# A change to a kernel

A Trainium2 kernel in Tile. Each change is traced through the code before it is run; then its result is given, and at the end why.

## The inputs

From the reference program:

~~~python
D_MODEL = 1024
BATCH = 1
SEQ = 1024
DEPTH = 2
N_MIXERS = 2
GRID_W = 64
EPS = 1e-6
ATT_HEADS = 8
ATT_KV_HEADS = 2
ATT_HEAD_DIM = 128
ATT_GROUP = ATT_HEADS // ATT_KV_HEADS
ATT_Q_BLOCK = 128
ROPE_THETA = 10000.0
ATT_Q_W = ATT_HEADS * ATT_HEAD_DIM
ATT_KV_W = ATT_KV_HEADS * ATT_HEAD_DIM
ATT_IN_W = 2 * ATT_Q_W + 2 * ATT_KV_W
GDN_QK_HEADS = 8
GDN_V_HEADS = 16
GDN_DK = 128
GDN_DV = 128
GDN_CONV = 5
GDN_CHUNK = 64
GDN_QK_W = GDN_QK_HEADS * GDN_DK
GDN_V_W = GDN_V_HEADS * GDN_DV
GDN_CONV_W = 2 * GDN_QK_W + GDN_V_W
GDN_IN_W = GDN_CONV_W + GDN_V_W + 4 * GDN_V_HEADS
D_FF = 2816
FFN_CONV = 3
kernel_name = "hybrid_axial_gqa_gated_deltanet_convffn_encoder"
_drawn_inputs = setup_inputs
def setup_inputs(seed: int = 0) -> dict:
    key = jax.random.key(seed)
    ks = jax.random.split(key, 24)
    n_attn = (DEPTH + N_MIXERS - 1) // N_MIXERS
    n_gdn = DEPTH // N_MIXERS
    f32 = jnp.float32
    def w(k, shape, fan_in):
        return jax.random.normal(k, shape, f32) * (fan_in ** -0.5)
    def gain(k, shape):
        return 1.0 + 0.02 * jax.random.normal(k, shape, f32)
    a_log = jnp.log(jax.random.uniform(ks[12], (n_gdn, 2, GDN_V_HEADS), f32, 1.0, 16.0))
    dt = jnp.exp(jax.random.uniform(ks[13], (n_gdn, 2, GDN_V_HEADS), f32,
                                    float(np.log(1e-3)), float(np.log(1e-1))))
    dt_bias = dt + jnp.log(-jnp.expm1(-dt))
    return {
        "x": jax.random.normal(ks[0], (BATCH, SEQ, D_MODEL), f32),
        "norm_mix": gain(ks[1], (DEPTH, D_MODEL)),
        "norm_ffn": gain(ks[2], (DEPTH, D_MODEL)),
        "norm_final": gain(ks[3], (D_MODEL,)),
        "attn_w_in": w(ks[4], (n_attn, D_MODEL, ATT_IN_W), D_MODEL),
        "attn_q_norm": gain(ks[5], (n_attn, ATT_HEAD_DIM)),
        "attn_k_norm": gain(ks[6], (n_attn, ATT_HEAD_DIM)),
        "attn_w_out": w(ks[7], (n_attn, ATT_Q_W, D_MODEL), ATT_Q_W),
        "gdn_w_in": w(ks[8], (n_gdn, D_MODEL, GDN_IN_W), D_MODEL),
        "gdn_conv_w": w(ks[9], (n_gdn, GDN_CONV, GDN_CONV_W), GDN_CONV),
        "gdn_conv_b": 0.02 * jax.random.normal(ks[10], (n_gdn, GDN_CONV_W), f32),
        "gdn_a_log": a_log,
        "gdn_dt_bias": dt_bias,
        "gdn_o_norm": gain(ks[14], (n_gdn, GDN_DV)),
        "gdn_w_out": w(ks[15], (n_gdn, GDN_V_W, D_MODEL), GDN_V_W),
        "ffn_w_up": w(ks[16], (DEPTH, D_MODEL, 2 * D_FF), D_MODEL),
        "ffn_conv_w": w(ks[17], (DEPTH, FFN_CONV, 2 * D_FF), FFN_CONV),
        "ffn_conv_b": 0.02 * jax.random.normal(ks[18], (DEPTH, 2 * D_FF), f32),
        "ffn_w_down": w(ks[19], (DEPTH, D_FF, D_MODEL), D_FF),
    }
def setup_inputs(seed=0):
    import zlib
    import numpy as np
    out = dict(_drawn_inputs(seed))
    spreads = {}
    factors = {'norm_mix': 3.372,
     'norm_final': 9.017,
     'attn_q_norm': 8.0,
     'attn_k_norm': 8.0,
     'gdn_conv_b': 3.17,
     'gdn_o_norm': 16.215,
     'norm_ffn': 4.991,
     'ffn_conv_b': 5.049}
    for name, (base, spread) in spreads.items():
        noise = np.random.default_rng([zlib.crc32(name.encode()), seed]).standard_normal(out[name].shape)
        drawn = base * np.exp(spread * noise) if base else spread * noise
        out[name] = __import__('jax').numpy.asarray(drawn.astype(out[name].dtype))
    for name, factor in factors.items():
        out[name] = (out[name] * factor).astype(out[name].dtype)
    return out
~~~

## The kernel

This version passes the check below. Parts that the changes do not touch are left out, as marked.

~~~python
from contextlib import ExitStack, contextmanager
from functools import partial
import numpy as np
import concourse.bass as bass
import concourse.tile as tile
from concourse import mybir
from concourse.bass_utils import run_bass_kernel_spmd
F32 = mybir.dt.float32
F32R = mybir.dt.float32r
F16 = mybir.dt.float16
AF = mybir.ActivationFunctionType
ALU = mybir.AluOpType
AX = mybir.AxisListType
PSUM = bass.MemoryType.PSUM
DRAM = bass.MemoryType.DRAM
P = 128
S = 1024
D = 1024
KT = D // P
NC = S // P
# ... lines 21 to 27 stand in the diff
HALVES = (slice(0, H2), slice(H2, S))
PARTS = (slice(0, H2), slice(H2, H2 + 2 * P), slice(H2 + 2 * P, S))
Q32 = [slice(32 * i, 32 * i + 32) for i in range(4)]
def flat(t):
    return t.rearrange("p a b -> p (a b)")
class Trunk:
    def __init__(self, ctx, tc, ap):
        self.tc, self.nc, self.ap = tc, tc.nc, ap
        nc = self.nc
        pool = lambda **k: ctx.enter_context(tc.tile_pool(reuse_waits="tile", **k))
        tc.cur_priority += 1000000
        self.const = pool(name="const", bufs=1)
        self.dram = pool(name="dram", bufs=1, space=DRAM)
        self.mm = pool(name="mm", bufs=2, space=PSUM)
        self.ring = "sp"
        self.wp = pool(name="wp", bufs=3)
        self.bp = pool(name="base", bufs=1)
        self.ones = self.const.tile([P, 1], F32, name="ones")
        nc.vector.memset(self.ones, 1.0)
        self.ident = self.load("ident", [P, P])
        self.power = self.const.tile([P, 16], F32, name="power")
        nc.vector.memset(self.power, -0.5)
        self.gain_mix = self.load("norm_mix", [P, 2, KT])
        self.gain_ffn = self.load("norm_ffn", [P, 2, KT])
        self.gain_final = self.load("norm_final", [P, KT])
    def load(self, name, shape, pool=None, src=None, bufs=None):
        t = (pool or self.const).tile(list(shape), F32, name=name, bufs=bufs)
        self.nc.sync.dma_start(out=t, in_=self.ap[name] if src is None else src)
        return t
    def base(self, i, dtype=F32R):
        return self.bp.tile([P, S], dtype, name=f"base{i}")
    def big(self):
        return self.mm.tile([P, S], F32, name="mm")
    def bank(self):
        return getattr(self, self.ring).tile([P, H2], F32, name=self.ring)
# ... lines 63 to 69 left out
    def banks(self, **bufs):
        ctx = ExitStack()
        for n, b in bufs.items():
            setattr(self, n, ctx.enter_context(self.tc.tile_pool(reuse_waits="tile", name=n, bufs=b, space=PSUM)))
        return ctx
    def spill(self, name, src, shape=(P, S)):
        t = self.dram.tile(list(shape), F32, name=name)
        self.nc.sync.dma_start(out=t, in_=src)
        return t
    def spill_h(self, name, parts=HALVES):
        t = [self.dram.tile([P, S], F32, name=f"{name}{k}") for k in range(KT)]
# ... lines 81 to 84 left out
    def split(self, src, hi, lo, engine=None):
        self.nc.scalar.copy(out=hi, in_=src)
        (engine or self.nc.vector).tensor_tensor(out=lo, in0=src, in1=hi.bitcast(F32), op=ALU.subtract)
    def weights(self, src, raws=None):
        kt, n = src.shape[1], src.shape[2]
        step = H2 // n
        out = []
        for k in range(0, kt, step):
            c = min(step, kt - k)
            raw = (raws or self.wp).tile([P, H2], F32, name="w_raw", bufs=RAWS if raws else 2)[:, :c * n]
            hi, lo = (t[:, :c * n] for t in self.pair(self.wp, "w", H2))
            self.nc.sync.dma_start(out=raw, in_=src[:, k:k + c].rearrange("p k n -> p (k n)"))
            self.split(raw, hi, lo)
            out += [(hi[:, i * n:(i + 1) * n], lo[:, i * n:(i + 1) * n]) for i in range(c)]
        return out
    def dense(self, acc, w, ys, halves=HALVES, first=True, last=True):
        n = len(ys)
        one = len(halves) == 1
        for k, ((hi, lo), (yh, yl)) in enumerate(zip(w, ys)):
            for t, (a, y) in enumerate(((hi, yh), (hi, yl), (lo, yh))):
                for hs in halves:
                    self.nc.tensor.matmul(acc if one else acc[:, hs], lhsT=a, rhs=y[:, hs],
                                          start=(first and k + t == 0), stop=(last and k == n - 1 and t == 2))
# ... lines 108 to 110 left out
    def pair(self, pool, tag="y", w=S):
        return (pool.tile([P, w], F32R, name=tag + "h"), pool.tile([P, w], F32R, name=tag + "l"))
# ... lines 113 to 129 left out
    def squares(self, x, cs, k):
        nc = self.nc
        if k == 0:
            nc.scalar.activation(out=self.ssq[:, cs], in_=x, func=AF.Square)
        else:
            sq = self.sqp.tile([P, H2], F32, name="sq", bufs=2)[:, :cs.stop - cs.start]
            nc.scalar.activation(out=sq, in_=x, func=AF.Square)
            nc.vector.tensor_tensor(out=self.ssq[:, cs], in0=self.ssq[:, cs], in1=sq, op=ALU.add)
# ... lines 138 to 145 left out
    def norm(self, h, gain, ys=None, out=None, between=None, tmp=None):
        nc = self.nc
        for i, hs in enumerate(HALVES):
            if i and between:
                between()
            with self.ahead(1 - i):
                if i and between:
                    accs = self.bank(), self.bank()
                else:
                    acc = self.big()
                    accs = [acc[:, b] for b in HALVES]
# ... lines 157 to 164 left out
    def rope(self, acc, gain, swap_gain, sq, tmp):
        nc = self.nc
        raw = tmp.tile([P, S], F32, name="t")
        sw = tmp.tile([P, S], F32, name="t")
        nc.scalar.copy(out=raw, in_=acc)
# ... lines 170 to 176 left out
    def attention(self):
        nc, tc, ap = self.nc, self.tc, self.ap
        w = ap["attn_in"]
        with ExitStack() as ctx, ExitStack() as right:
            kv = right.enter_context(tc.tile_pool(reuse_waits="tile", name="kv", bufs=1, side="right"))
            tmp = right.enter_context(tc.tile_pool(reuse_waits="tile", name="tmp", bufs=5, side="right"))
# ... lines 183 to 188 left out
            qd, gd = [], []
            with tc.tile_pool(reuse_waits="tile", name="yp", bufs=KT) as yp, tc.tile_pool(reuse_waits="tile", name="rp", bufs=1) as rp:
# ... lines 191 to 200 left out
                ys = [self.pair(yp) for _ in range(KT)]
# ... lines 202 to 211 left out
                def keys(j, r, sq):
# ... lines 213 to 216 left out
                    for i, hs in enumerate(HALVES):
                        bc = self.spread(rk[:, 4 * i:4 * i + 4])
                        nc.vector.tensor_tensor(out=r[:, hs], in0=r[:, hs], in1=bc, op=ALU.mult)
                    self.split(r, *kp)
                    ks.append(kp)
                def queries(h, acc):
                    sq = tmp.tile([P, S], F32, name="t")
                    r = self.rope(acc, gains[:, 0:1], gains[:, 1:2], sq, tmp)
                    tot = self.bank()
# ... lines 226 to 229 left out
                def gate(h, acc):
                    sg = tmp.tile([P, S], F32, name="t")
                    nc.scalar.activation(out=sg, in_=acc, func=AF.Sigmoid)
                    gd.append(self.spill(f"gd{h}", sg))
                for j in range(2):
                    self.half_dense(acc[j], w[NH + j], ys, 1)
                first = turned(0, acc[0])
                accs = [self.bank() for _ in range(4)]
                for k in range(0, KT, 2):
                    for (hi, lo), (yh, yl) in zip(self.weights(ap["attn_v"][:, k:k + 2]), ys[k:k + 2]):
                        for i in range(NC):
                            for n, (a, b) in enumerate(((yh, hi), (yl, hi), (yh, lo))):
                                nc.tensor.matmul(accs[i // 2][:, i % 2 * 256:(i % 2 + 1) * 256],
                                                 lhsT=a[:, i * P:(i + 1) * P], rhs=b, start=(yh is ys[0][0] and i % 2 + n == 0),
                                                 stop=(yh is ys[-1][0] and i % 2 == 1 and n == 2))
                for i in range(4):
                    self.split(accs[i], flat(vh[:, 2 * i:2 * i + 2]), flat(vl[:, 2 * i:2 * i + 2]))
                keys(*first)
                last = lambda: keys(*turned(1, acc[1]))
                for h in range(NH):
                    q = proj(h)
                    last()
                    last = partial(queries, h, q)
                acc = proj(NH + 2)
                last()
                heads = Heads(self, qd, gd, ks, vh, vl, scale, tmp)
                heads.first()
# ... lines 257 to 259 left out
            olo = ctx.enter_context(tc.tile_pool(reuse_waits="tile", name="olo", bufs=1))
            with tc.tile_pool(reuse_waits="tile", name="qp", bufs=2) as qp, tc.tile_pool(reuse_waits="tile", name="pt", bufs=4) as ptp:
                ys = heads.run(olo, qp, ptp)
            right.close()
            self.out_proj(lambda m: ap["attn_out"][m], ys, lambda m: ap["xT"][m])
    def out_proj(self, w, ys, res):
        self.open_operands()
        self.open_h()
        with self.tc.tile_pool(reuse_waits="tile", name="ot", bufs=2) as ot:
            for cs in PARTS:
                n = cs.stop - cs.start
                for m0 in (0, 4):
                    accs = [self.bank()[:, :n] for _ in range(4)]
                    for k0, k1 in ((0, 4), (4, KT)) if cs.start + m0 == 0 else ((0, KT),):
                        for m in range(m0, m0 + 4):
                            wm = self.weights(w(m)[:, k0:k1], ot)
                            self.dense(accs[m - m0], wm, ys[k0:k1], [cs], first=(k0 == 0), last=(k1 == KT))
                            if k1 == KT:
                                r = ot.tile([P, H2], F32, name="res")[:, :n]
                                self.nc.sync.dma_start(out=r, in_=res(m)[:, cs])
                                self.nc.vector.tensor_tensor(out=self.h[m][:, cs], in0=accs[m - m0], in1=r, op=ALU.add)
                                self.squares(self.h[m][:, cs], cs, m)
    def open_operands(self):
        self.ops = ExitStack()
# ... lines 284 to 319 stand in the diff
        w = self.weights(ap["gdn_ab"])
        for hs in HALVES:
            acc = self.bank()[:64]
            self.dense(acc, w, ys, [hs])
            nc.scalar.copy(out=rows[:, hs], in_=acc)
        acc = self.bank()
        for n in range(NC):
            nc.tensor.transpose(out=acc[:, n * 64:(n + 1) * 64], in_=rows[:, n * P:(n + 1) * P],
                                identity=self.ident[:64, :64])
        ab = acc.rearrange("p (n d a j v) -> p d a j n v", n=NC, d=2, a=2, v=2)
        heads = lambda t: t.rearrange("p (j n v) -> p j n v", j=8, n=NC)
        every = lambda t: t.rearrange("p (j v) -> p j v", v=2).unsqueeze(2).broadcast_to([P, 8, NC, 2])
        dtb = self.load("dtb", [P, 2, 16], dp, ap["gdn_dt"].partition_broadcast(P))
        alog = self.load("alog", [P, 2, 16], dp, ap["gdn_alog"].partition_broadcast(P))
        tri = dp.tile([P, 4, P], F32, name="pr", bufs=6)[:, :2]
        nc.sync.dma_start(out=tri, in_=ap["tri"])
# ... lines 336 to 339 left out
        for d in range(2):
            nc.vector.tensor_tensor(out=heads(x[:, 0, d]), in0=ab[:, d, 0], in1=every(dtb[:, d]), op=ALU.add)
# ... lines 342 to 344 left out
        t = [flat(work()) for _ in range(4)]
        nc.vector.scalar_tensor_tensor(out=t[0], in0=xf, scalar=-1.0, in1=xf, op0=ALU.mult, op1=ALU.max)
        nc.scalar.activation(out=t[0], in_=t[0], func=AF.Exp, scale=-1.0)
        nc.vector.tensor_scalar(out=t[1], in0=t[0], scalar1=1.0, scalar2=None, op0=ALU.add)
        nc.scalar.activation(out=t[2], in_=t[1], func=AF.Ln)
        nc.vector.tensor_scalar(out=t[3], in0=t[1], scalar1=-1.0, scalar2=None, op0=ALU.add)
        nc.vector.tensor_tensor(out=t[0], in0=t[0], in1=t[3], op=ALU.subtract)
        nc.vector.reciprocal(out=t[1], in_=t[1])
        nc.vector.tensor_tensor(out=t[0], in0=t[0], in1=t[1], op=ALU.mult)
        nc.vector.tensor_tensor(out=t[0], in0=t[0], in1=t[2], op=ALU.add)
        nc.vector.scalar_tensor_tensor(out=sp.rearrange("p a d m -> p (a d m)"), in0=xf, scalar=0.0, in1=t[0],
                                       op0=ALU.max, op1=ALU.add)
# ... lines 357 to 360 left out
        acc = self.bank()
# ... lines 362 to 370 left out
        nc.vector.scalar_tensor_tensor(out=flat(self.ebias), in0=sp[:, 1].rearrange("p d m -> p (d m)"),
                                       scalar=-1.0, in1=flat(gc), op0=ALU.mult, op1=ALU.subtract)
        nc.scalar.activation(out=flat(self.egl), in_=tot, func=AF.Exp)
        nc.vector.tensor_tensor(out=t[0][:, :2 * P], in0=tot, in1=flat(self.ebias), op=ALU.add)
        nc.scalar.activation(out=flat(self.yds), in_=t[0][:, :2 * P], func=AF.Exp)
        rows = self.bank()
# ... lines 377 to 379 left out
        nc.scalar.copy(out=flat(rs), in_=rows[:, :2 * P])
        self.grow = self.dram.tile([2, P, P], F32, name="grow")
# ... lines 382 to 392 left out
    def gdn_in(self, j, ys, tmp, dp, begun=None):
# ... lines 394 to 401 left out
        def put(i, t):
            nc.sync.dma_start(out=pk[:, :, i].rearrange("n p c -> p n c"), in_=t.rearrange("p (n c) -> p n c", n=NC))
# ... lines 404 to 461 left out
    def decay(self, j, d, kks, qks, dp):
        nc = self.nc
        ah, al, prs = {}, {}, {}
        for i in (range(4) if d == 0 else range(3, -1, -1)):
# ... lines 466 to 468 left out
            m0 = 16 * j + 4 * i
# ... lines 470 to 484 left out
    def delta_buffers(self, dp):
# ... lines 486 to 494 left out
        half = {}
        for n, w in (("mask4", P), ("id32", 32), ("ident", P)):
            t = self.load(n, [P, w], dp) if n != "ident" else self.ident
            half[n] = dp.tile([P, w], F16, name=n + "_16", bufs=1)
# ... lines 499 to 503 left out
    def inverse(self, d, ah, al, dp):
        nc = self.nc
        ax, bx, t0, w0 = (self.zb[n] for n in ("ax", "bx", "t0", "w0"))
        up = [(Q32[i], Q32[i + 1]) for i in (0, 2)]
# ... lines 508 to 554 left out
        acc = packed()
# ... lines 556 to 561 left out
        acc = packed()
# ... lines 563 to 569 left out
        for h in range(2):
            ms = range(8 * h, 8 * h + 8)
# ... lines 572 to 583 left out
        for h in (range(4) if d == 0 else range(3, -1, -1)):
            ms = range(4 * h, 4 * h + 4)
# ... lines 586 to 683 left out
    def gdn(self):
        nc, tc, ap = self.nc, self.tc, self.ap
        self.pk, self.rq, self.zd, self.od = [], [], {}, []
        with ExitStack() as left, ExitStack() as right:
# ... lines 688 to 691 left out
            yp = yps.enter_context(tc.tile_pool(reuse_waits="tile", name="yp", bufs=KT))
            ys = self.halved_rows(yp)
            xd = self.spill_h("xd")
# ... lines 695 to 700 left out
            dp = right.enter_context(tc.tile_pool(reuse_waits="tile", name="dp", bufs=1, side="right"))
            tmp = right.enter_context(tc.tile_pool(reuse_waits="tile", name="tmp", bufs=3, side="right"))
# ... lines 703 to 707 left out
            for j in range(8):
                if j < 7:
                    grams[j + 1] = self.gdn_in(j + 1, ys, tmp, dp)
                if j == 6:
                    yps.close()
                    oy, st = (left.enter_context(tc.tile_pool(reuse_waits="tile", name=n, bufs=b))
# ... lines 714 to 734 left out
            os = self.split_rows(self.od[8:], oy, HALVES, lambda: self.wp.tile([P, H2], F32, name="w_raw", bufs=2))
# ... lines 736 to 750 left out
    def open_h(self):
        self.hp = ExitStack()
        hp = self.hp.enter_context(self.tc.tile_pool(reuse_waits="tile", name="hp", bufs=1, side="right"))
        self.h = [hp.tile([P, S], F32, name=f"h{k}") for k in range(KT)]
        self.open_squares(hp)
    def run(self, out, start, stop):
        nc, tc = self.nc, self.tc
        self.psum = self.banks(sp=4)
        if start > 0:
            if start % 2:
                self.open_operands()
            self.open_h()
            for k in range(KT):
                nc.sync.dma_start(out=self.h[k], in_=self.ap["xT"][k])
                for i, hs in enumerate(HALVES):
                    self.squares(self.h[k][:, hs], hs, k)
        stages = [self.attention, lambda: self.ffn_layer(0), self.gdn, lambda: self.ffn_layer(1)]
        for f in stages[start:stop]:
            f()
        if stop == 5:
            self.norm(self.h, self.gain_final,
                      out=lambda k, i, y: nc.sync.dma_start(out=out[k][:, HALVES[i]], in_=y))
        else:
            for k in range(KT):
                nc.sync.dma_start(out=out[k], in_=self.h[k])
        self.hp.close()
        if stop % 2 and stop < 5:
            self.ops.close()
        self.psum.close()
class UpProjection:
    def __init__(self, trunk, layer, us, gp):
        self.t, self.nc, self.us, self.gp, self.b = trunk, trunk.nc, us, gp, trunk.b
        self.w = trunk.ap["ffn_up"][layer]
        for n, i in (("t4", 0), ("22", 4)):
            self.b[n] = [[t[:, hs] for hs in HALVES] for t in (trunk.base(i + k) for k in range(4))]
        self.b["t3"] = [trunk.pair(us, f"t3{k}", H2) for k in range(4)]
        self.cw = trunk.load("ffn_cw", [P, 2 * NFF, 4], us, trunk.ap["ffn_cw"][layer], bufs=1)
        self.started = []
    def src(self, f, r, k):
        return self.w[r * NFF + f][:, 4 * k:4 * k + 4]
    def tokens(self, gain):
        t, nc, h = self.t, self.nc, self.t.h
        n = [0]
        def engine():
            n[0] += 1
            return nc.vector if n[0] % 3 else nc.gpsimd
        def sub(x, z, out):
            engine().tensor_tensor(out=out, in0=x, in1=z, op=ALU.subtract)
        def put(name, k, xs, x):
            hi, lo = self.b[name][k]
            t.split(x, hi[:, xs], lo[:, xs], engine())
        with t.ahead(1):
            acc = t.big()
            bc = t.scales(HALVES[0], *(acc[:, b] for b in HALVES))
        for k in range(KT):
            x = h[k][:, HALVES[0]]
            t.scaled(x, x, gain[:, k:k + 1], bc)
            put("11" if k < 4 else "21", k % 4, slice(0, H2), x)
        ys = []
        for part, cs in enumerate(PARTS[1:]):
            xs = slice(cs.start - H2, cs.stop - H2)
            y = [[h[k][:, xs], h[k][:, cs]] for k in range(KT)]
            ys.append((xs, y))
            acc = t.bank() if part else t.big()
            with t.ahead(2):
                bc = t.scales(cs, acc[:, :2 * P], acc[:, H2 - 2 * P:H2] if part else acc[:, H2:H2 + 2 * P])
            if part == 1:
                with t.ahead(1):
                    self.start(2)
            for k in range(4):
                t.scaled(y[k][1], y[k][1], gain[:, k:k + 1], bc)
                sub(y[k][1], y[k][0], y[k][0])
                put("t1", k, xs, y[k][0])
            for k in range(4):
                t.scaled(y[k + 4][1], y[k + 4][1], gain[:, k + 4:k + 5], bc)
                sub(y[k + 4][1], y[k][0], y[k][0])
                put("t2", k, xs, y[k][0])
        for xs, y in ys:
            for k in range(4):
                sub(y[k + 4][1], y[k][1], y[k][1])
                put("t3", k, xs, y[k][1])
            for k in range(4):
                sub(y[k + 4][0], y[k][0], y[k + 4][0])
                put("t4", k, xs, y[k + 4][0])
                put("22", k, xs, y[k + 4][1])
    def start(self, n):
        for _ in range(n):
            p1, p25, ua = self.begin()
            for k, (acc, name) in enumerate(((p1, "11"), (p25[:, HALVES[0]], "21"))):
                self.t.dense(acc, self.t.weights(self.src(len(self.started), 0, k)), self.b[name], [slice(0, H2)])
            self.nc.scalar.copy(out=ua[:, HALVES[0]], in_=p1)
            self.started.append((p25, ua))
    def begin(self):
        return self.t.bank(), self.t.big(), self.us.tile([P, S], F32, name="ua", bufs=2)
    def operands(self, f):
# ... lines 846 to 852 stand in the diff
                x = slot(f"a{r}{k}")
                nc.sync.dma_start(out=x, in_=self.src(f, r, k).rearrange("p k n -> p (k n)"))
                raw.append(x)
        a11, a12, a21, a22 = raw
        s = [slot("s") for _ in range(4)]
        for i, (x, z, op, e) in enumerate(((a21, a22, ALU.add, nc.gpsimd), (s[0], a11, ALU.subtract, nc.vector),
                                           (a11, a21, ALU.subtract, nc.gpsimd), (a12, s[1], ALU.subtract, nc.vector))):
            e.tensor_tensor(out=s[i], in0=x, in1=z, op=op)
        return {"p1": (a11, "11"), "p2": (a12, "21"), "p5": (s[0], "t1"), "p6": (s[1], "t2"), "p7": (s[2], "t3"),
                "p4": (a22, "t4"), "p3": (s[3], "22")}
    def product(self, acc, ops, name):
        x, col = ops[name]
        hi, lo = self.t.pair(self.t.wp, "w", H2)
        self.t.split(x, hi, lo, self.nc.gpsimd if name in ("p6", "p4") else self.nc.vector)
# ... lines 867 to 873 stand in the diff
            nc.vector.tensor_tensor(out=out, in0=acc, in1=x, op=ALU.add)
        for f in range(NFF):
            early = f < len(self.started)
            with t.ahead(early):
                ops = self.operands(f)
            if early:
                p25, ua = self.started[f]
            else:
                p1, p25, ua = self.begin()
                nc.scalar.copy(out=ua[:, HALVES[0]], in_=self.product(p1, ops, "p1"))
                self.product(p25[:, HALVES[0]], ops, "p2")
            p2, p5 = (p25[:, hs] for hs in HALVES)
            ub = up.tile([P, S], F32, name="ub", bufs=2)
            u2 = self.us.tile([P, H2], F32, name="u2", bufs=1)
            (ua0, ua1), (ub0, ub1) = ([u[:, hs] for hs in HALVES] for u in (ua, ub))
            with t.ahead(early):
                self.product(p5, ops, "p5")
                p6 = self.product(t.bank(), ops, "p6")
            add(u2, ua0, p6)
            add(ua0, ua0, p2)
            add(ua1, u2, p5)
            add(ub1, u2, self.product(t.bank(), ops, "p7"))
            add(ub0, ub1, self.product(t.bank(), ops, "p4"))
# ... lines 897 to 904 stand in the diff
                nc.vector.scalar_tensor_tensor(out=c[:, :S - 1], in0=u[:, 1:], scalar=cw[:, i, 2:3],
                                               in1=c[:, :S - 1], op0=ALU.mult, op1=ALU.add)
# ... lines 907 to 936 stand in the diff
    def __getitem__(self, idx):
        i = idx[1].start // H2
        return self.tiles[i][:, idx[1].start - i * H2:idx[1].stop - i * H2]
class Heads:
    def __init__(self, trunk, qd, gd, ks, vh, vl, scale, tmp):
        self.t, self.nc = trunk, trunk.nc
        self.qd, self.gd, self.ks, self.vh, self.vl, self.scale, self.tmp = qd, gd, ks, vh, vl, scale, tmp
        self.groups = [(h, i) for h in range(NH) for i in range(2)]
        self.qs, self.sgs, self.ps, self.accs, self.waiting, self.ys = {}, {}, {0: []}, {}, [], []
    def queries(self, g, pair):
        h, half = self.groups[g]
        q = self.tmp.tile([P, S], F32, name="t")[:, :H2]
        self.nc.sync.dma_start(out=q, in_=self.qd[h][:, HALVES[half]])
        self.qs[g] = pair
        self.t.split(q, *pair)
    def gate(self, g):
        h, half = self.groups[g]
        self.sgs[g] = self.tmp.tile([P, H2], F32, name="sg", bufs=3)
        self.nc.sync.dma_start(out=self.sgs[g], in_=self.gd[h][:, HALVES[half]])
    def first(self):
        self.queries(0, [self.t.base(k)[:, :H2] for k in (2, 3)])
        for i in range(4):
            self.scores(0, self.t.base(4 + i, F32))
    def scores(self, g, p):
        nc = self.nc
        h, half = self.groups[g]
# ... lines 963 to 966 left out
        acc = self.t.big()
        tok = slice(i * P, (i + 1) * P)
        for n, (a, b) in enumerate(((qh, kh), (qh, kl), (ql, kh))):
            for s in HALVES:
                nc.tensor.matmul(acc[:, s], lhsT=a[:, tok], rhs=b[:, s], start=n == 0, stop=n == 2)
        i += 4 * half
# ... lines 973 to 980 left out
    def weigh(self):
        nc = self.nc
        g, j, (ph, pl) = self.waiting.pop(0)
        h, half = self.groups[g]
        if j == 0:
            self.accs[g] = self.t.bank()
        vc = slice(h // 4 * P, (h // 4 + 1) * P)
        for n, (a, b) in enumerate(((self.vh, ph), (self.vh, pl), (self.vl, ph))):
            nc.tensor.matmul(self.accs[g], lhsT=a[:, j, vc], rhs=b, start=(j + n == 0), stop=(j == NC - 1 and n == 2))
        if j == NC - 1:
            hs = HALVES[half]
            hi, lo = (y[:, hs] for y in self.ys[h])
            og = self.tmp.tile([P, S], F32, name="t")[:, :H2]
            nc.vector.tensor_tensor(out=og, in0=self.accs.pop(g), in1=self.sgs.pop(g), op=ALU.mult)
            self.t.split(og, hi, lo)
    def run(self, olo, qp, ptp):
        nc, t = self.nc, self.t
        self.ys = [(t.base(h), olo.tile([P, S], F32R, name=f"ol{h}")) for h in range(NH)]
        self.gate(0)
        for g, (h, half) in enumerate(self.groups):
            if g + 1 < len(self.groups):
                self.queries(g + 1, t.pair(qp, "q", H2))
                self.gate(g + 1)
            self.ps[g + 1] = []
            for j in range(NC):
                if g + 1 < len(self.groups) and j % 2 == 0:
                    self.scores(g + 1, qp.tile([P, S], F32, name="p", bufs=8))
                pt = t.bank()
                for i in range(4):
                    nc.tensor.transpose(out=pt[:, i * P:(i + 1) * P], in_=self.ps[g][i][:, j * P:(j + 1) * P],
                                        identity=t.ident)
                self.waiting.append((g, j, t.pair(ptp, "p", H2)))
                t.split(pt, *self.waiting[-1][2])
                if len(self.waiting) > LAG:
                    self.weigh()
            del self.ps[g]
        while self.waiting:
            self.weigh()
        return self.ys
def tiles(w, kt):
    k, n = w.shape
    return np.ascontiguousarray(w.reshape(k // P, P, n // P, P).transpose(2, 1, 0, 3))
def lanes(v):
    v = v.reshape(v.shape[:-1] + (-1, P))
    return np.ascontiguousarray(np.moveaxis(v, -1, 0))
def arrays(i):
    a = {}
    a["xT"] = np.ascontiguousarray(i["x"][0].T).reshape(KT, P, S)
    a["ident"] = np.eye(P, dtype=np.float32)
    a["norm_ffn"] = lanes(i["norm_ffn"])
# ... lines 1031 to 1037 stand in the diff
    a["attn_v"] = np.ascontiguousarray(w[:, 10 * P:12 * P].reshape(KT, P, 256).transpose(1, 0, 2))
    a["attn_out"] = tiles(i["attn_w_out"][0], KT)
    sw = np.arange(P).reshape(4, 32)[[1, 0, 3, 2]].reshape(-1)
    qg, kg = i["attn_q_norm"][0], i["attn_k_norm"][0]
    a["attn_gain"] = np.ascontiguousarray(np.stack([qg, qg[sw], kg, kg[sw]], 1))
    a["cos"], a["sin"] = rope_tables()
    a["norm_final"] = lanes(i["norm_final"])
    w = i["gdn_w_in"][0]
    a["gdn_in"] = tiles(w[:, :48 * P], KT)
    a["gdn_ab"] = np.ascontiguousarray(w[:, 48 * P:].reshape(KT, P, 64).transpose(1, 0, 2))
    a["gdn_out"] = tiles(i["gdn_w_out"][0], 16)
    cwb = np.concatenate([i["gdn_conv_w"][0], i["gdn_conv_b"]], 0)
    a["gdn_cw"] = np.ascontiguousarray(lanes(cwb).transpose(0, 2, 1))
    a["gdn_dt"] = i["gdn_dt_bias"][0]
    a["gdn_alog"] = i["gdn_a_log"][0]
    a["gdn_gain"] = i["gdn_o_norm"][0].reshape(P, 1)
    a.update(delta_constants())
    return a
def delta_constants():
    f = np.float32
    r = np.arange(P)
    le = r[:, None] <= r[None, :]
    a = {"tri": np.ascontiguousarray(np.stack([le, le.T], 1).astype(f))}
    a["maskneg"] = np.ascontiguousarray(np.where(np.stack([le, le.T], 1), 0.0, -1e30).astype(f))
    a["negoff"] = (np.eye(P) - 1).astype(f)
    a["mask4"] = (r[:, None] // 4 == r[None, :] // 4).astype(f)
    row, col = r[:, None] % 32, np.arange(32)[None, :]
# ... lines 1065 to 1069 left out
    lv = np.stack([np.stack([m(b) for b in (4, 8, 16)], 1) for m in (lower, upper)], 1)
    a["lvl"] = np.ascontiguousarray(lv.astype(f))
    return a
def rope_tables():
    f = np.float32
    inv = f(10000.0) ** (-(np.arange(32, dtype=f) * f(2.0) / f(64)))
    row = np.repeat(np.arange(16), 64).astype(f)
    col = np.tile(np.arange(64), 16).astype(f)
    ang = np.concatenate([inv[:, None] * row, inv[:, None] * col]).astype(f)
    c, s = np.cos(ang), np.sin(ang)
    cos = np.concatenate([c[:32], c[:32], c[32:], c[32:]])
    sin = np.concatenate([-s[:32], s[:32], -s[32:], s[32:]])
    return cos.astype(f), sin.astype(f)
def build(nc, arrs, start=0, stop=5):
    ap = {n: nc.dram_tensor(f"in_{n}_dram", v.shape, mybir.dt.from_np(v.dtype), kind="ExternalInput").ap()
          for n, v in arrs.items()}
    out = nc.dram_tensor("out_0_dram", (KT, P, S), F32, kind="ExternalOutput").ap()
    with tile.TileContext(nc) as tc, ExitStack() as ctx:
        Trunk(ctx, tc, ap).run(out, start, stop)
def kernel(**inputs):
    import concourse.bacc as bacc
    arrs = arrays({n: np.asarray(v) for n, v in inputs.items()})
# ... lines 1092 to 1095 left out
    return np.ascontiguousarray(got.reshape(D, S).T).reshape(1, S, D)
~~~

## The check

Each version is built for the chip and then run in the instruction-level simulator with its race detector on. The run must end, and the outputs must be finite and agree with the reference within bounds. A version can fail by a data race, a semaphore race, a deadlock, NaN or inf, wrong values, a read of memory that it has not written, or a refusal by the build. The simulator fills memory that was never written with NaN and refuses most reads of bytes that still belong to an earlier tile. Tile gives a tile its slot at its first write; tiles of one tag take their slots in the order in which the code first writes them, while other ready work may be reordered; a deadlock over slots is found when the kernel is built.

## Change 1, to the kernel above

~~~diff
--- before.py
+++ after.py
@@ -21,7 +21,8 @@
 NH = 8
 EPS = 1e-6
 NFF = 22
-G_FIRST, G_MORE = 6, 21
+NP = NFF // 2
+G_FIRST = 5
 LAG = 2
 RAWS = 7
 H2 = S // 2
@@ -284,36 +285,19 @@
         pool = self.ops.enter_context(self.tc.tile_pool(reuse_waits="tile", name="ops", bufs=1, side="right"))
         self.b = {n: [self.pair(pool, f"{n}{k}", H2) for k in range(4)] for n in ("11", "21", "t1", "t2")}
     def ffn_layer(self, layer):
-        nc, tc, ap = self.nc, self.tc, self.ap
-        gd = [self.dram.tile([P, S], F32, name=f"g{layer}_{f}") for f in range(NFF)]
+        tc = self.tc
         xd = self.spill_h(f"xf{layer}_", PARTS)
         with ExitStack() as ctx:
-            gs = GatedRows(self, gd, ctx)
+            down = DownProjection(self, layer, xd, ctx)
             with tc.tile_pool(reuse_waits="tile", name="us", bufs=1) as us:
-                up = UpProjection(self, layer, us, gs.gp)
+                up = UpProjection(self, layer, us, down.gp)
                 up.tokens(self.gain_ffn[:, layer])
                 self.hp.close()
                 with tc.tile_pool(reuse_waits="tile", name="up", bufs=2) as pool:
-                    up.run(pool, gs)
+                    up.run(pool, down)
             self.ops.close()
             self.open_h()
-            gs.more()
-            self.ffn_down(layer, gs, xd)
-    def ffn_down(self, layer, gs, xd):
-        nc, ap = self.nc, self.ap
-        for i, hs in enumerate(HALVES):
-            g = gs.half(i)
-            for m0 in (0, 4):
-                accs = [self.bank() for _ in range(4)]
-                for k0, k1 in (((0, 4), (4, 8), (8, 12), (12, 16), (16, NFF)) if m0 == 0 else ((0, NFF),)):
-                    for m in range(4):
-                        w = self.weights(ap["ffn_down"][layer, m0 + m][:, k0:k1])
-                        self.dense(accs[m], w, g[k0:k1], [slice(0, H2)], first=(k0 == 0), last=(k1 == NFF))
-                        if k1 == NFF:
-                            r = gs.raw()
-                            nc.sync.dma_start(out=r, in_=xd[m0 + m][:, hs])
-                            nc.vector.tensor_tensor(out=self.h[m0 + m][:, hs], in0=accs[m], in1=r, op=ALU.add)
-                            self.squares(self.h[m0 + m][:, hs], hs, m0 + m)
+            down.run()
     def gates(self, ys, dp, tmp):
         nc, ap = self.nc, self.ap
         rows = tmp.tile([P, S], F32, name="t")[:64]
@@ -846,7 +830,7 @@
         nc, raw = self.nc, []
         slot = lambda n: self.up.tile([P, H2], F32, name=n, bufs=2 if n[0] == "a" else 3)
         if f < 2:
-            free = iter([self.gp.tile([P, H2], F32, name=n) for n in 3 * ("gh", "gl")])
+            free = iter([self.gp.tile([P, H2], F32, name=n) for n in (3 - f) * ("gh", "gl")])
             slot = lambda n, up=slot: next(free, None) or up(n)
         for r in range(2):
             for k in range(2):
@@ -867,7 +851,7 @@
         w = [(hi[:, k * P:(k + 1) * P], lo[:, k * P:(k + 1) * P]) for k in range(4)]
         self.t.dense(acc, w, self.b[col], [slice(0, H2)])
         return acc
-    def run(self, up, gs):
+    def run(self, up, down):
         t, nc = self.t, self.nc
         self.up, cw = up, self.cw
         def add(out, x, acc):
@@ -897,8 +881,8 @@
             add(ub1, ub1, p5)
             add(ua1, ua1, self.product(t.bank(), ops, "p3"))
             ts = []
-            for u, i in ((ua, f), (ub, NFF + f)):
-                c = up.tile([P, S], F32, name="t", bufs=2)
+            for u, i, n in ((ua, f, 2), (ub, NFF + f, 1)):
+                c = up.tile([P, S], F32, name=f"t{n}", bufs=n)
                 nc.scalar.activation(out=c, in_=u, func=AF.Identity, scale=cw[:, i, 1:2], bias=cw[:, i, 3:4])
                 nc.vector.scalar_tensor_tensor(out=c[:, 1:], in0=u[:, :S - 1], scalar=cw[:, i, 0:1],
                                                in1=c[:, 1:], op0=ALU.mult, op1=ALU.add)
@@ -907,30 +891,128 @@
                 ts.append(c)
             nc.scalar.activation(out=ts[0], in_=ts[0], func=AF.Silu)
             nc.vector.tensor_tensor(out=ts[0], in0=ts[0], in1=ts[1], op=ALU.mult)
-            nc.sync.dma_start(out=gs.gd[f], in_=ts[0])
+            down.take(f, ts[0], up)
             if f == NFF - 4:
-                gs.prefetch()
-class GatedRows:
-    def __init__(self, trunk, gd, ctx):
-        self.t, self.gd, self.ctx = trunk, gd, ctx
-        self.gp = ctx.enter_context(trunk.tc.tile_pool(reuse_waits="tile", name="gp", bufs=G_FIRST))
-        self.rp = ctx.enter_context(trunk.tc.tile_pool(reuse_waits="tile", name="rp", bufs=2))
+                down.prefetch()
+class DownProjection:
+    def __init__(self, trunk, layer, xd, ctx):
+        self.t, self.nc, self.xd, self.ctx = trunk, trunk.nc, xd, ctx
+        self.w = trunk.ap["ffn_down"][layer]
+        self.gd = {n: [trunk.dram.tile([P, H2], F32, name=f"g{layer}_{n}_{p}") for p in range(NP)]
+                   for n in ("11", "21", "22", "t1", "t2", "t3", "t4")}
+        pool = lambda **k: ctx.enter_context(trunk.tc.tile_pool(reuse_waits="tile", **k))
+        self.gp = pool(name="gp", bufs=G_FIRST)
+        self.rp = pool(name="rp", bufs=2)
+    def take(self, f, g, pool):
+        nc = self.nc
+        put = lambda n, x: nc.sync.dma_start(out=self.gd[n][f // 2], in_=x)
+        sub = lambda out, x, z: nc.gpsimd.tensor_tensor(out=out, in0=x, in1=z, op=ALU.subtract)
+        g0, g1 = (g[:, hs] for hs in HALVES)
+        if f % 2 == 0:
+            put("11", g0)
+            self.even = g0, g1
+            return
+        b11, b12 = self.even
+        put("21", g0)
+        put("22", g1)
+        t3 = pool.tile([P, H2], F32, name="t3", bufs=1)
+        sub(b11, b12, b11)
+        put("t1", b11)
+        sub(t3, g1, b12)
+        put("t3", t3)
+        sub(b12, g1, b11)
+        put("t2", b12)
+        sub(g0, g0, b12)
+        put("t4", g0)
     def prefetch(self):
-        self.ready = [self.get(f, 0, self.gp) for f in range(G_FIRST)]
+        self.ready = [self.tokens("11", p) for p in range(G_FIRST)]
     def raw(self):
         return self.rp.tile([P, H2], F32, name="raw")
-    def get(self, f, i, pool):
+    def tokens(self, name, p, pair=None):
         r = self.raw()
-        self.t.nc.sync.dma_start(out=r, in_=self.gd[f][:, HALVES[i]])
-        p = self.t.pair(pool, "g", H2)
-        self.t.split(r, *p)
-        return p
-    def more(self):
-        self.gm = self.ctx.enter_context(self.t.tc.tile_pool(reuse_waits="tile", name="gm", bufs=G_MORE))
-    def half(self, i):
-        pools = [self.gp] * G_FIRST + [self.gm] * (NFF - G_FIRST)
-        out = self.ready if i == 0 else []
-        return out + [self.get(f, i, pools[f]) for f in range(len(out), NFF)]
+        self.nc.sync.dma_start(out=r, in_=self.gd[name][p])
+        pair = pair or self.t.pair(self.gp, "g", H2)
+        self.t.split(r, *pair)
+        return pair
+    def load(self, x, i, j, p):
+        self.nc.sync.dma_start(out=x, in_=self.w[(2 * p + j) * P:(2 * p + j + 1) * P, i * H2:(i + 1) * H2])
+        return x
+    def run(self):
+        t, nc = self.t, self.nc
+        gm = self.ctx.enter_context(t.tc.tile_pool(reuse_waits="tile", name="gm", bufs=1))
+        slot = lambda n, dtype=F32: [gm.tile([P, H2], dtype, name=f"{n}_{p}") for p in range(NP)]
+        base = [t.base(i, F32)[:, hs] for i in range(8) for hs in HALVES]
+        u, a12 = base[:4], base[4:4 + NP]
+        a11, a21, a22, s = (slot(n) for n in ("a11", "a21", "a22", "s"))
+        h = lambda m, i: t.h[m][:, HALVES[i]]
+        def weights(p, x, pair=None):
+            pair = pair or t.pair(t.wp, "w", H2)
+            t.split(x, *pair)
+            return pair
+        def product(name, x, ms=range(4), ys=None, keep=None):
+            acc = t.big()
+            accs = [acc[:, HALVES[0]], acc[:, HALVES[1]], t.bank(), t.bank()][:len(ms)]
+            for p in range(NP):
+                w = x(p)
+                y = ys(p) if ys else self.tokens(name, p)
+                for acc, m in zip(accs, ms):
+                    t.dense(acc, [[a[:, m * P:(m + 1) * P] for a in w]], [y], [slice(0, H2)],
+                            first=p == 0, last=p == NP - 1)
+            return list(zip(ms, accs))
+        def residual(m, i):
+            r = self.raw()
+            nc.sync.dma_start(out=r, in_=self.xd[m][:, HALVES[i]])
+            return r
+        def add(out, x, z, engine=nc.vector):
+            engine.tensor_tensor(out=out, in0=x, in1=z, op=ALU.add)
+        def sub(out, x, z, engine=nc.vector):
+            engine.tensor_tensor(out=out, in0=x, in1=z, op=ALU.subtract)
+            return out
+        def done(m, i, first):
+            t.squares(h(m, i), HALVES[i], 0 if first else 1)
+        def w1(p):
+            raw = t.wp.tile([P, H2], F32, name="w_raw", bufs=2)
+            return weights(p, self.load(raw, 0, 0, p))
+        for m, acc in product("11", w1, ys=lambda p: self.ready[p] if p < G_FIRST else self.tokens("11", p)):
+            nc.scalar.copy(out=u[m], in_=acc)
+            add(h(m, 0), acc, residual(m, 0))
+        for m, acc in product("21", lambda p: weights(p, self.load(a12[p], 0, 1, p))):
+            add(h(m, 0), acc, h(m, 0))
+            done(m, 0, m == 0)
+        def w5(p):
+            for j, a in enumerate((a21, a22)):
+                self.load(a[p], 1, j, p)
+            add(s[p], a21[p], a22[p], nc.gpsimd)
+            return weights(p, s[p])
+        for m, acc in product("t1", w5):
+            for k in (m, 4 + m):
+                add(h(k, 1), acc, residual(k, 1))
+        def w6(p):
+            self.load(a11[p], 0, 0, p)
+            sub(s[p], s[p], a11[p], nc.gpsimd)
+            return weights(p, s[p])
+        for m, acc in product("t2", w6):
+            add(u[m], acc, u[m])
+            add(h(m, 1), h(m, 1), u[m], nc.gpsimd)
+        for m, acc in product("t3", lambda p: weights(p, sub(a21[p], a11[p], a21[p], nc.gpsimd))):
+            add(u[m], acc, u[m])
+            add(h(4 + m, 1), h(4 + m, 1), u[m], nc.gpsimd)
+            done(4 + m, 1, m == 0)
+            r = residual(4 + m, 0)
+            add(h(4 + m, 0), r, u[m], nc.gpsimd)
+        for m, acc in product("t4", lambda p: weights(p, a22[p])):
+            add(h(4 + m, 0), acc, h(4 + m, 0))
+            done(4 + m, 0, False)
+        for p in range(NP):
+            sub(a12[p], a12[p], s[p], nc.gpsimd)
+        sides = [list(zip(*(slot(n, F32R) for n in names))) for names in (("a11", "a21"), ("s", "a22"))]
+        for p in range(NP):
+            weights(p, a12[p], sides[0][p])
+            self.tokens("22", p, sides[1][p])
+        for ms in ((0, 1, 2), (3,)):
+            for m, acc in product("22", lambda p: sides[0][p], ms, lambda p: sides[1][p]):
+                add(h(m, 1), acc, h(m, 1))
+                done(m, 1, False)
 class Halved:
     def __init__(self, *tiles):
         self.tiles = tiles
@@ -1031,7 +1113,7 @@
     cwb = np.concatenate([i["ffn_conv_w"], i["ffn_conv_b"][:, None]], 1)
     a["ffn_cw"] = np.ascontiguousarray(lanes(cwb).transpose(1, 0, 3, 2))
     a["ffn_up"] = np.stack([tiles(w, KT) for w in i["ffn_w_up"]])
-    a["ffn_down"] = np.stack([tiles(w, NFF) for w in i["ffn_w_down"]])
+    a["ffn_down"] = i["ffn_w_down"]
     a["norm_mix"] = lanes(i["norm_mix"])
     w = i["attn_w_in"][0]
     a["attn_in"] = tiles(np.concatenate([w[:, :10 * P], w[:, 12 * P:]], 1), KT)
~~~

### Trace

1. Hunks in order.
- Constants: `NP` = 11, `G_FIRST` 6 to 5, `G_MORE` gone.
- `ffn_layer`/`ffn_down`: `GatedRows` gives way to `DownProjection`; `down.run()` follows `open_h()`.
- `operands`: `(3 - f) * ("gh", "gl")` borrows from `gp`.
- `UpProjection.run`: tag "t" becomes "t2" (2 slots) and "t1" (1 slot); the `gd[f]` store becomes `down.take`.
- `DownProjection`: seven DRAM families of [128, 512], pools `gp`, `rp`, `gm`, base tiles, and PSUM tags "mm" and "sp".
- Host: `ffn_down` is passed untiled.

2. Do the borrowed slots in `operands` fit? At f=0 six tiles are taken (3 gh, 3 gl), covering four raws plus s0 and s1. At f=1 four tiles are taken (2 gh, 2 gl), covering the raws. Total 5 and 5, equal to `G_FIRST`. "s" has 3 slots: f0 writes s2 and s3; f1 s0 takes the third; f1 s1 waits for f0 s2 (freed after p7's split); f1 s2 waits for f0 s3 (after p3); f1 s3 waits for f1 s0 (after p5's split and s1). Could this close a cycle? Nothing in f0's p7 or p3 waits on an f1 tile, and p5 of f1 needs only s0. A steady trip, f≥2, has the same form with s3 waiting on s0. No cycle is present.

3. `take`, pair f=0, 1. Even: `put("11", g0)` stores B11 and `self.even` keeps both halves of the "t2" tile. Odd: "21" and "22" are stored; `sub(b11, b12, b11)` gives T1=B12-B11; `sub(t3, g1, b12)` gives T3=B22-B12; `sub(b12, g1, b11)` gives T2=B22-T1; `sub(g0, g0, b12)` gives B21-T2. Each overwrite follows a DMA or a read of the same bytes, which Tile tracks as WAR. T3 reads b12 before T2 replaces it. Two "t2" slots hold f and f+1; f+2 waits for the even tile's last store, "t2", issued in f+1's `take`. Last pair f=20, 21 writes index 10. No missing entry among 7×11. GpSimd sees only SBUF here.

4. Prefetch at f=18 reads "11" for p=0..4, written at f=0, 2, 4, 6, 8. The five pairs use `gp`, whose borrowed tiles died with f=0 and 1. In `run`, `tokens("11", 5)` waits for ready[0], freed by the first trip's matmuls. Order holds.

5. Space while `up` is open, in bytes, printed tags only. const 768; `wp` 4096+12288=16384; base 32768; `gp` 5·2·2048=20480; `rp` 4096; `ops` 65536; `us` 16384+704+8192+2048=27328; `up`: a 16384, s 6144, ub 8192, t2 8192, t1 4096, t3 2048=45056. Sum 212416. The Trainium skill, on SBUF, gives about 208 KiB usable, about 212,800. The old sum was 210368. About 400 bytes remain, so an unseen const or `wp` tag of more than that would be refused. `ssq` and `sq` appear to belong to `open_squares(hp)`, closed by `self.hp.close()` before `up` opens; its body is left out. The printed lines fit.

6. Space in `down.run`. `gm` holds 4 names × 11 × 2048 = 90112; with `gp` 20480 it is 110592. Before: 21·2·2048=86016 plus 24576 = 110592. Equal. `sides` reuses the same tag names with bufs 1, so adds nothing.

7. Weights and shapes. `load` takes rows (2p+j)·128 and 512 columns of [2816, 1024]; p=10, j=1 ends at row 2816, in bounds. `a[:, m*P:(m+1)*P]` is [128,128] of the pair. `dense` gets one weight pair, one token pair and one half, so `acc` is used whole; start is at p=0,t=0 and stop at p=10,t=2. Operands are F32R written by `split`, as elsewhere.

8. PSUM. Each product takes one "mm" tile (two banks) and two "sp" banks: four accumulators, one 512-wide fp32 bank each. The zero region of a starting matmul is its whole 2 KiB bank, per the Trainium skill's PSUM rules; no two groups share one. Is an unwritten bank harmful? For `ms=(0,1,2)` one `t.bank()` goes unused, for `(3,)` two do. A slot comes only at a first write, so they hold none.

9. Algebra. `w5`: s=a21+a22=S1. `w6`: s=S1-a11=S2. t3: a21=a11-a21=S3. Last: a12=A12-S2=S4.
u=P1; t2 makes u=P1+P6, and h(m,1)=x+P5+u; t3 makes u+=P7, h(4+m,1)=x+P5+u, h(4+m,0)=x+u; t4 adds A22(B21-T2), i.e. the right sign; "22" adds S4·B22 to h(m,1). h(m,0)=x+P1+P2. All four blocks are the Winograd sums.

10. First writes. h(m,0) at "11"; h(0..7,1) at "t1" through `for k in (m, 4 + m)`; h(4+m,0) at t3, before t4 reads it. u is written by `nc.scalar.copy(out=u[m], in_=acc)`. a12 is loaded in "21" and used at the end; base indices 4..14 fit in 16 halves, and base7's second half is never touched. a11 is loaded in `w6`, ahead of the t3 subtraction.

11. Squares. Half 0 starts with `done(m, 0, m == 0)` at m=0 of "21", then seven adds (three there, four at t4). Half 1 starts at m=0 of t3, with three there and four in "22". Each m appears once, after its final h value.

12. Second generation slots. `sides` writes a11/a21 and s/a22. The old a11 is last read in t3's subtraction, a21 in t3's split, a22 in t4's split, s in `sub(a12[p], a12[p], s[p]`. All precede in program order, so releases come before the new writes without a cycle. Both "22" passes read those same pairs.

13. `raw` has two slots: order is tokens of a product, then its residuals, then the next product's tokens. Residuals in t1 wait on that product's accumulators, whose tokens came earlier. Closed.

14. Engine rules: each VectorE add has a single PSUM input (`acc`); GpSimd touches h, u and weights only, all SBUF. `acc` is read by ScalarE then VectorE in "11"; Tile serializes same-bank accesses of two engines within a tile. For layer 1 the names `g1_...` are distinct.

15. Weighing. No fault follows from the printed lines. Rounding grows a little from the extra sums in fp32, with hi/lo products kept; the bounds are not printed. The riskiest new access is the reuse of the a22 and s slots for the "22" token pairs, closed by the a12 subtraction loop and t4 preceding it. The residual risk is the roughly 400 spare bytes of step 5. A pass is forecast.

Verdict before the run: it passes the check (chance of passing: 83 in 100).

### Result

The version deadlocked.

~~~text
DeadlockException: Deadlock detected!
Tile base2_9644 (needed by I-9978, InstDMACopy from kernel.py::938) is waiting for a slot of tag 'base2' (without tag= or offset=, a tile's tag is its name) of pool 'base' (bufs=1); all of that tag's slots are held by base2_9643.
Tile base3_9646 (needed by I-10024, InstDMACopy from kernel.py::938) is waiting for a slot of tag 'base3' (without tag= or offset=, a tile's tag is its name) of pool 'base' (bufs=1); all of that tag's slots are held by base3_9645.
Tile base4_9648 (needed by I-10070, InstDMACopy from kernel.py::938) is waiting for a slot of tag 'base4' (without tag= or offset=, a tile's tag is its name) of pool 'base' (bufs=1); all of that tag's slots are held by base4_9647.
Tile base5_9650 (needed by I-10116, InstDMACopy from kernel.py::938) is waiting for a slot of tag 'base5' (without tag= or offset=, a tile's tag is its name) of pool 'base' (bufs=1); all of that tag's slots are held by base5_9649.
Tile base6_9652 (needed by I-10162, InstDMACopy from kernel.py::938) is waiting for a slot of tag 'base6' (without tag= or offset=, a tile's tag is its name) of pool 'base' (bufs=1); all of that tag's slots are held by base6_9651.
Tile base0_9640 (needed by I-9940, InstTensorCopy from kernel.py::977) is waiting for a slot of tag 'base0' (without tag= or offset=, a tile's tag is its name) of pool 'base' (bufs=1); all of that tag's slots are held by base0_9639.
Tile base1_9642 (needed by I-9948, InstTensorCopy from kernel.py::977) is waiting for a slot of tag 'base1' (without tag= or offset=, a tile's tag is its name) of pool 'base' (bufs=1); all of that tag's slots are held by base1_9641.
Tile raw_9960 (needed by I-9961, InstDMACopy from kernel.py::933) is waiting for a slot of tag 'raw' (without tag= or offset=, a tile's tag is its name) of pool 'rp' (bufs=2); all of that tag's slots are held by raw_9941, raw_9949.
[cut]
~~~

## Trying a fix

The message has second tiles of base0 to base6 waiting, each behind a first tile of its own tag in pool base (bufs=1). The added line that fills the list `base` calls `t.base(i, F32)` inside the loop over `HALVES`: sixteen tiles for eight slots. `u` takes both tiles of base0 and base1. `u[0]` holds base0 until the t3 product, while the copy into `u[1]` in "11" needs base0_9642's counterpart, base0_9640, first. `a12` does the same with base2 to base6: the even entry lives until the final split, its neighbour is loaded during "21". The raw wait, held by raw_9941 and raw_9949, likely follows from the stuck copies; the message is cut. A repair can give both halves one tile. More slots would exceed the space. `UpProjection` already slices each base tile once allocated.

~~~diff
--- before.py
+++ after.py
@@ -942,5 +942,5 @@
         gm = self.ctx.enter_context(t.tc.tile_pool(reuse_waits="tile", name="gm", bufs=1))
         slot = lambda n, dtype=F32: [gm.tile([P, H2], dtype, name=f"{n}_{p}") for p in range(NP)]
-        base = [t.base(i, F32)[:, hs] for i in range(8) for hs in HALVES]
+        base = [b[:, hs] for b in [t.base(i, F32) for i in range(8)] for hs in HALVES]
         u, a12 = base[:4], base[4:4 + NP]
         a11, a21, a22, s = (slot(n) for n in ("a11", "a21", "a22", "s"))
~~~

Eight tiles now fill eight slots, and entries 2i and 2i+1 are disjoint halves of one tile, so no half waits for another. Their predecessors are the up projection's operands, all read earlier. Space is unchanged: `gm` still takes 90112 bytes. The shared tiles live until their later half is done, which no later write in the product sequence contests. Remaining risks are a second slot cycle behind the cut text, a race, or rounding growth from the Winograd sums. Chance of passing: 85 in 100.

The patched version passed the check.

The run confirms that allocating each base tile once lets the check pass, with no second fault behind it; the patched version was not run on a chip. The patch cures the fault for the check and gives up no part of the change. In "base0_9642's counterpart, base0_9640", the first name is wrong: 9642 belongs to base1, and base0_9640 waits for base0_9639. No other printed place needs mending.

## Why change 1 failed

A tag of a pool with `bufs=1` has one slot where its tiles pass no `bufs` of their own, and every call of `base` makes a new tile of that tag. A second tile's first write therefore waits until the first tile's last use, and if that use in turn waits for the write, the build finds a deadlock. Here the load of `a12[1]` waits for the last use of `a12[0]`, the final split, which comes after the final subtraction. That subtraction needs `s[0]` as `w6` leaves it, and `w6` overwrites `s[0]` only after the split in `w5` has read it into a "wh" tile. Tiles of one tag are first written in the code's order, so that "wh" tile comes behind the one that the split of `a12[1]` writes. The code gives the slot counts, and the message confirms the waits. Before the change `ffn_down` took no base tiles, and `UpProjection` called `trunk.base(i + k)` once per tile before it sliced the halves.

On a chip. The build stops while the instructions are being ordered, so no program exists and nothing reaches a chip.

The trace in hindsight. Step 10 went wrong: "base indices 4..14 fit in 16 halves, and base7's second half is never touched". It assumed that the sixteen entries were halves of eight tiles, which holds only in the patched version. The printed `base` method returns a fresh `self.bp.tile(...)` on each call. Counting the calls, then setting the last use of `u[0]` in "t3" against the first write of `u[1]` in "11", shows a wait that has to be followed for a cycle.

Step 13 closed "raw" by order of issue without asking whether a residual's consumer could stall; `add(h(m, 0), acc, residual(m, 0))` follows the blocked copy in the code. Step 12 considered reuse of the `gm` tags but never asked the same of the base tags. Step 15's "No fault follows from the printed lines" falls with step 10.

Step 14's list of what GpSimd touches leaves out the residual tile in `add(h(4 + m, 0), r, u[m], nc.gpsimd)`, which is also in SBUF, so its conclusion stands.

To carry over. When a change slices tiles from a helper that allocates on each call, count the calls inside the comprehension against the tag's `bufs`, and compare each tile's last use with the next same-tag tile's first write.
